# Expert overflow blocks on the vector engine: where the per-expert counts are read from PSUM, and where the slot shift is waited for

A Trainium2 kernel in raw Bass, reviewed for correctness before it was run.

## The reference

~~~python
import math
import jax, jax.numpy as jnp
from jax import lax
import numpy as np
D_MODEL = 1024
BATCH = 1
SEQ = 256
DEPTH = 2
DEC_BATCH = 8
DEC_SEQ = 8
PAST_LEN = 2048
PAGE_SIZE = 128
CHUNK = 128
D_A = D_MODEL // 2
CH_A = 128
G_A = D_A // CH_A
D_B = D_MODEL // 2
EXPAND_B = 128
H_B = D_B // EXPAND_B
DK_B = EXPAND_B
DV_B = D_B // H_B
HGRN_CHUNK = 64
SPLITS = [D_A, D_A, D_B, D_B, D_B, D_B, D_MODEL, D_MODEL]
IN_COLS = sum(SPLITS)
D_FF = ((8 * D_MODEL // 3 + 127) // 128) * 128
N_EXPERTS = 8
TOP_K = 2
N_DENSE = (DEPTH + 1) // 2
N_MOE = DEPTH // 2
EPS = 1e-6
kernel_name = "gmlp_hgrn2_gated_hybrid_step"
def rms_norm(x, g):
    xf = x.astype(jnp.float32)
    y = xf * lax.rsqrt(jnp.mean(xf * xf, axis=-1, keepdims=True) + EPS)
    return (y * g.astype(jnp.float32)).astype(x.dtype)
def layer_norm(x, g, b):
    xf = x.astype(jnp.float32)
    mu = jnp.mean(xf, axis=-1, keepdims=True)
    xc = xf - mu
    y = xc * lax.rsqrt(jnp.mean(xc * xc, axis=-1, keepdims=True) + EPS)
    return (y * g.astype(jnp.float32) + b.astype(jnp.float32)).astype(x.dtype)
def chunk_spatial_gate(u, v, w_s, b_s):
    bsz, L, _ = v.shape
    n = -(-L // CHUNK)
    pad = n * CHUNK - L
    vp = jnp.pad(v, ((0, 0), (0, pad), (0, 0))).reshape(bsz, n, CHUNK, G_A, CH_A)
    w = w_s * jnp.tril(jnp.ones((CHUNK, CHUNK), w_s.dtype))
    mixed = jnp.einsum('gts,bnsgc->bntgc', w, vp) + b_s.T[None, None, :, :, None]
    mixed = mixed.reshape(bsz, n * CHUNK, D_A)[:, :L]
    return u * mixed
def hgrn2_recurrence(q, logf, k, v, s0):
    bsz, L, H, _ = q.shape
    DV = v.shape[-1]
    C = math.gcd(L, HGRN_CHUNK)
    n = L // C
    def to_chunks(t):
        return t.reshape(bsz, n, C, H, t.shape[-1]).swapaxes(0, 1)
    causal = jnp.tril(jnp.ones((C, C), bool))[None, :, :, None, None]
    def step(S, inp):
        qc, gc, kc, vc = inp
        G = jnp.cumsum(gc, axis=1)
        o_inter = jnp.einsum('bthd,bhdv->bthv', qc * jnp.exp(G), S)
        decay = jnp.exp(jnp.where(causal, G[:, :, None] - G[:, None, :], -jnp.inf))
        scores = jnp.einsum('bthd,bshd,btshd->bhts', qc, kc, decay)
        o_intra = jnp.einsum('bhts,bshv->bthv', scores, vc)
        G_last = G[:, -1]
        k_dec = kc * jnp.exp(G_last[:, None] - G)
        S = jnp.exp(G_last)[..., None] * S + jnp.einsum('bshd,bshv->bhdv', k_dec, vc)
        return S, o_inter + o_intra
    S, o = lax.scan(step, s0, (to_chunks(q), to_chunks(logf), to_chunks(k), to_chunks(v)))
    return o.swapaxes(0, 1).reshape(bsz, L, H, DV), S
def token_mixer(xn, s0, lb, w_in, ln_v_g, ln_v_b, w_spatial, b_spatial, hgrn_norm_g,
                w_branch_a, w_branch_b, w_out):
    bsz, L, _ = xn.shape
    z = xn @ w_in
    cuts = list(np.cumsum(SPLITS)[:-1])
    u, v, q, fz, iz, gz, gate_a, gate_b = jnp.split(z, cuts, axis=-1)
    u = jax.nn.gelu(u, approximate=False)
    v = layer_norm(jax.nn.gelu(v, approximate=False), ln_v_g, ln_v_b)
    a = chunk_spatial_gate(u, v, w_spatial, b_spatial)
    logf = jnp.logaddexp(jnp.log(lb), jnp.log1p(-lb) + jax.nn.log_sigmoid(fz.astype(jnp.float32)))
    kf = -jnp.expm1(logf)
    qf = jax.nn.silu(q.astype(jnp.float32))
    shp = (bsz, L, H_B, DK_B)
    o, s_new = hgrn2_recurrence(qf.reshape(shp), logf.reshape(shp), kf.reshape(shp),
                                iz.astype(jnp.float32).reshape(bsz, L, H_B, DV_B), s0)
    o = o * lax.rsqrt(jnp.mean(o * o, axis=-1, keepdims=True) + EPS)
    o = o * hgrn_norm_g.astype(jnp.float32).reshape(H_B, DV_B)
    b = o.reshape(bsz, L, D_B).astype(xn.dtype) * jax.nn.silu(gz)
    merged = jax.nn.sigmoid(gate_a) * (a @ w_branch_a) + jax.nn.sigmoid(gate_b) * (b @ w_branch_b)
    return merged @ w_out, s_new, v
def swiglu(h, w_gate, w_up, w_down):
    return (jax.nn.silu(h @ w_gate) * (h @ w_up)) @ w_down
def moe_swiglu(h, router_w, w_gate, w_up, w_down):
    logits = (h @ router_w).astype(jnp.float32)
    top_v, top_i = lax.top_k(logits, TOP_K)
    gates = jax.nn.softmax(top_v, axis=-1)
    combine = jnp.sum(jax.nn.one_hot(top_i, N_EXPERTS, dtype=jnp.float32) * gates[..., None], axis=-2)
    combine = combine.astype(h.dtype)
    out = jnp.zeros_like(h)
    for e in range(N_EXPERTS):
        out = out + combine[..., e:e + 1] * swiglu(h, w_gate[e], w_up[e], w_down[e])
    return out
def trunk(x, s_in, collect_rows, params):
    (norm_mix_g, w_in, ln_v_g, ln_v_b, w_spatial, b_spatial, lower_bounds, hgrn_norm_g,
     w_branch_a, w_branch_b, w_out, norm_ffn_g, dense_w_gate, dense_w_up, dense_w_down,
     router_w, moe_w_gate, moe_w_up, moe_w_down, final_norm_g) = params
    lb_cum = jnp.cumsum(jax.nn.softmax(lower_bounds.astype(jnp.float32), axis=0), axis=0)
    lb_all = lb_cum - lb_cum[0:1]
    h = x
    states, rows = [], []
    for l in range(DEPTH):
        mix, s_new, v = token_mixer(rms_norm(h, norm_mix_g[l]), s_in[l], lb_all[l], w_in[l],
                                    ln_v_g[l], ln_v_b[l], w_spatial[l], b_spatial[l],
                                    hgrn_norm_g[l], w_branch_a[l], w_branch_b[l], w_out[l])
        h = h + mix
        hn = rms_norm(h, norm_ffn_g[l])
        if l % 2 == 0:
            i = l // 2
            h = h + swiglu(hn, dense_w_gate[i], dense_w_up[i], dense_w_down[i])
        else:
            i = l // 2
            h = h + moe_swiglu(hn, router_w[i], moe_w_gate[i], moe_w_up[i], moe_w_down[i])
        states.append(s_new)
        if collect_rows:
            rows.append(v)
    y = rms_norm(h, final_norm_g)
    new_rows = jnp.stack(rows) if collect_rows else None
    return y, jnp.stack(states), new_rows
def setup_inputs(seed: int = 0) -> dict:
    key = jax.random.key(seed)
    ks = jax.random.split(key, 24)
    f32 = jnp.float32
    def nrm(k, shape, scale):
        return jax.random.normal(k, shape, f32) * scale
    def gain(k, shape):
        return 1.0 + 0.05 * jax.random.normal(k, shape, f32)
    return {
        "x_prompt": nrm(ks[0], (BATCH, SEQ, D_MODEL), 1.0),
        "x_sample": nrm(ks[1], (DEC_BATCH, DEC_SEQ, D_MODEL), 1.0),
        "state_hgrn": nrm(ks[2], (DEPTH, DEC_BATCH, H_B, DK_B, DV_B), 0.5),
        "norm_mix_g": gain(ks[3], (DEPTH, D_MODEL)),
        "w_in": nrm(ks[4], (DEPTH, D_MODEL, IN_COLS), D_MODEL ** -0.5),
        "ln_v_g": gain(ks[5], (DEPTH, D_A)),
        "ln_v_b": nrm(ks[6], (DEPTH, D_A), 0.02),
        "w_spatial": nrm(ks[7], (DEPTH, G_A, CHUNK, CHUNK), CHUNK ** -0.5),
        "b_spatial": gain(ks[8], (DEPTH, G_A, CHUNK)),
        "lower_bounds": nrm(ks[9], (DEPTH, D_B), 0.5),
        "hgrn_norm_g": gain(ks[10], (DEPTH, D_B)),
        "w_branch_a": nrm(ks[11], (DEPTH, D_A, D_MODEL), D_A ** -0.5),
        "w_branch_b": nrm(ks[12], (DEPTH, D_B, D_MODEL), D_B ** -0.5),
        "w_out": nrm(ks[13], (DEPTH, D_MODEL, D_MODEL), D_MODEL ** -0.5),
        "norm_ffn_g": gain(ks[14], (DEPTH, D_MODEL)),
        "dense_w_gate": nrm(ks[15], (N_DENSE, D_MODEL, D_FF), D_MODEL ** -0.5),
        "dense_w_up": nrm(ks[16], (N_DENSE, D_MODEL, D_FF), D_MODEL ** -0.5),
        "dense_w_down": nrm(ks[17], (N_DENSE, D_FF, D_MODEL), D_FF ** -0.5),
        "router_w": nrm(ks[18], (N_MOE, D_MODEL, N_EXPERTS), D_MODEL ** -0.5),
        "moe_w_gate": nrm(ks[19], (N_MOE, N_EXPERTS, D_MODEL, D_FF), D_MODEL ** -0.5),
        "moe_w_up": nrm(ks[20], (N_MOE, N_EXPERTS, D_MODEL, D_FF), D_MODEL ** -0.5),
        "moe_w_down": nrm(ks[21], (N_MOE, N_EXPERTS, D_FF, D_MODEL), D_FF ** -0.5),
        "final_norm_g": gain(ks[22], (D_MODEL,)),
    }
def reference(x_prompt, x_sample, state_hgrn, norm_mix_g, w_in, ln_v_g, ln_v_b, w_spatial,
              b_spatial, lower_bounds, hgrn_norm_g, w_branch_a, w_branch_b, w_out, norm_ffn_g,
              dense_w_gate, dense_w_up, dense_w_down, router_w, moe_w_gate, moe_w_up,
              moe_w_down, final_norm_g):
    params = (norm_mix_g, w_in, ln_v_g, ln_v_b, w_spatial, b_spatial, lower_bounds, hgrn_norm_g,
              w_branch_a, w_branch_b, w_out, norm_ffn_g, dense_w_gate, dense_w_up, dense_w_down,
              router_w, moe_w_gate, moe_w_up, moe_w_down, final_norm_g)
    s_zero = jnp.zeros((DEPTH, x_prompt.shape[0], H_B, DK_B, DV_B), jnp.float32)
    y_prompt, s_prompt, _ = trunk(x_prompt, s_zero, False, params)
    y_sample, s_sample, v_rows = trunk(x_sample, state_hgrn.astype(jnp.float32), True, params)
    new_state_hgrn_prompt = s_prompt.astype(x_prompt.dtype)
    new_state_hgrn_sample = s_sample.astype(state_hgrn.dtype)
    new_state_chunk_v_sample = v_rows
    return (y_prompt, y_sample, new_state_hgrn_prompt, new_state_hgrn_sample, new_state_chunk_v_sample)
_drawn_inputs = setup_inputs
def setup_inputs(seed=0):
    import zlib
    import numpy as np
    out = dict(_drawn_inputs(seed))
    spreads = {}
    factors = {}
    for name, (base, spread) in spreads.items():
        noise = np.random.default_rng([zlib.crc32(name.encode()), seed]).standard_normal(out[name].shape)
        drawn = base * np.exp(spread * noise) if base else spread * noise
        out[name] = __import__('jax').numpy.asarray(drawn.astype(out[name].dtype))
    for name, factor in factors.items():
        out[name] = (out[name] * factor).astype(out[name].dtype)
    return out
~~~

## The kernel before

This version passed the check below.

Parts that the change does not touch are left out, as marked.

~~~python
import concourse.bass as bass
from concourse import mybir
from contextlib import ExitStack
def hybrid_trunk_program(nc, A, OUT):
    F = mybir.dt.float32
    R = mybir.dt.float32r
    I32 = mybir.dt.int32
    U32 = mybir.dt.uint32
    ALU = mybir.AluOpType
    ACT = mybir.ActivationFunctionType
    D = A["x_prompt"].shape[2]
    TP = A["x_prompt"].shape[1]
    NSEQ, LS = A["x_sample"].shape[0], A["x_sample"].shape[1]
    T = TP + NSEQ * LS
    LAYERS = A["w_in"].shape[0]
    KD = D // 128
    DA = A["ln_v_g"].shape[1]
    H = DA // 128
    FF = A["dense_w_gate"].shape[2]
    KF = FF // 128
    NE = A["router_w"].shape[2]
    TOK = [(0, 128), (128, 128), (256, 64)]
    NT = len(TOK)
    CH = 64
    NPC = TP // CH
    PAIRS = TP // 128
    EPS = 1e-6
    LEVELS = [32, 16, 8, 4, 2, 1]
    COL = {"u": 0, "v": DA, "q": 2 * DA, "forget": 3 * DA, "value": 4 * DA, "out_gate": 5 * DA,
           "gate_a": 6 * DA, "gate_b": 6 * DA + D}
    CHUNK = 2048
    SLOTS = 3
    BANKS = 4
# ... lines 34 to 58 left out
    MIX = [("forget", 0), ("forget", 1), ("q", 0), ("q", 1), ("value", 0), ("value", 1), ("v", 0), ("v", 1),
# ... lines 60 to 62 left out
    KCUT = [(0, 8), (8, 8), (16, KF - 16)]
    FFN = [(s, i) for i in range(KF // 2) for s in ("gate", "up")] + \
# ... lines 65 to 90 left out
    NDENSE = len(chunks)
    assert NDENSE % SLOTS == 0
    groups = [(512 * j, min(512, FF - 512 * j)) for j in range(-(-FF // 512))]
    ECH = []
# ... lines 95 to 101 left out
    NEC = len(ECH)
    assert NEC % SLOTS == 0
    NG = len(groups)
    closing = {(s, j): max(i for i, x in enumerate(ECH) if x[0] == s and x[1] == j)
               for s in ("gate", "up") for j in range(NG)}
    CAP = 128
# ... lines 108 to 135 left out
    NROW = 2 * LAYERS * KD + 2 * LAYERS * H
# ... lines 137 to 157 left out
    BLOCKS = -(-T // CAP)
    NMORE = (BLOCKS - 1) * NE
    full = place("more_blocks", [128, NMORE], I32)
    items = place("block_items", [128, NMORE], I32)
    fullf = place("more_blocks_f", [128, 3, NMORE])
    rw = place("router", [128, KD, NE])
    region = at[0]
# ... lines 165 to 172 left out
    V = later("value", [128, NT, DA], F, o); o += 4 * NT * DA
# ... lines 174 to 179 left out
    Z = later("level_product", [128, H, T], F, o); o += W5
    e_at = o
    E = later("level_decay", [128, H, T], F, o); o += W5
    Q = later("query", [128, H, T], F, o); o += W5
    k_at = o
    K = later("key", [128, H, T], F, o); o += W5
    g_at = o
    G = later("log_decay", [128, H, T], F, o); o += W5
    kdt = later("key_decayed_tok", [128, NT, DA], F, o)
    osq = later("out_squares", [128, H, T], F, o); o += 4 * NT * DA
    QE = later("query_decayed", [128, H, T], F, o); o += W5
# ... lines 191 to 218 left out
    Y = later("expert_out", [128, D], F, m_at + 8 * NT * CAP + 4 * T)
# ... lines 220 to 233 left out
    bank = [ctx.enter_context(nc.psum_tensor(f"bank{i}", [128, 512], F)) for i in range(8)]
    def sem(name):
        return ctx.enter_context(nc.semaphore(name))
# ... lines 237 to 347 left out
    columns_ready = sem("slot_and_gate_columns_ready")
    shift_done = sem("slots_shifted")
    MB = mark_after[-1]
    OUTS = [(t, hf_) for t in range(NT) for hf_ in range(2)]
    SUM_BANK = [2, 3, 6, 7, 4, 5]
    ROW_BANK = [0, 1, 2, 3, 5, 6]
    NO = len(OUTS)
# ... lines 355 to 374 left out
    TV = 64 // NSEQ
    NLEV = len(LEVELS)
    SCORES = PAIRS + 1
    NSCORE = sum(SCORES if lv <= LS // 2 else PAIRS for lv in [0] + LEVELS)
# ... lines 379 to 385 left out
    P_MIX, P_FFN, P_LB, P_HG = 0, LAYERS * KD, 2 * LAYERS * KD, 2 * LAYERS * KD + LAYERS * H
# ... lines 387 to 403 left out
    def _(pool):
# ... lines 405 to 427 left out
        link(nc.gpsimd.iota(iota[:], pattern=[[1, 128]], base=0, channel_multiplier=0,
                            allow_small_or_imprecise_dtypes=True))
        link(nc.gpsimd.memset(lmask[:], 0))
        link(nc.gpsimd.affine_select(out=lmask[:, 0, :], in_=lmask[:, 0, :], compare_op=ALU.not_equal, fill=1.0, base=0,
# ... lines 432 to 489 left out
    def _(act):
# ... lines 491 to 502 left out
        def square(n, j):
# ... lines 504 to 510 left out
            fn(sq[:, j % 2, :], h[:, j, :], ACT.Square).then_inc(squared, 1)
        def norm(n, parts=True):
            act.wait_ge(stat_psum, n + 1)
            if n:
# ... lines 515 to 534 left out
        for L in range(LAYERS):
# ... lines 536 to 635 left out
            if L % 2 == 0:
# ... lines 637 to 641 left out
                for i, (sec, part) in enumerate(FFN):
# ... lines 643 to 653 left out
                    if sec == "down" and part % 3 == 2:
                        for j in (0, 1):
                            square(2 * L + 2, 2 * (part // 3) + j)
        norm(2 * LAYERS - 1, parts=False)
        act.wait_ge(pstate_out, 16 * LAYERS)
        act.wait_ge(vrow_out, 16 * LAYERS)
# ... lines 660 to 675 left out
        def high_of(item, i):
# ... lines 677 to 679 left out
            fn(whi[:, i % SLOTS, 0:n], raw[:, i % SLOTS, 0:n], ACT.Copy).then_inc(high_done, 1)
        def expert(item, first, ahead):
            if first:
                for i in range(SLOTS):
                    high_of(item, i)
                expert_in_high(item)
            for i, (kind, j, part, k0, kt, c0, cols) in enumerate(ECH):
                if kind == "gate" and i == closing[(kind, j)]:
# ... lines 688 to 690 left out
                    fn(sge[:, j % 2, 0:cols], bank[2 * (j % 2)][:, 0:cols], ACT.Silu).then_inc(gate_emptied, 1)
                if i + SLOTS < NEC or ahead:
                    high_of(item, i + SLOTS)
                if kind == "up" and i == closing[(kind, j)]:
                    if j:
                        hidden_high(item, j - 1)
                    if j == NG - 1:
                        if ahead:
                            expert_in_high(item + 1)
                        hidden_high(item, j)
# ... lines 701 to 708 left out
        with act.Fori(0, NE - 1) as e:
            expert(e, False, True)
        expert(NE - 1, False, False)
        extra_blocks(act, table_ready, lambda item, n: expert(item, True, False))
        for t, (_, sz) in enumerate(TOK):
            act.wait_ge(fsq_ready, t + 1)
            fn(rf[0:sz, t:t + 1], ssf[0:sz, t:t + 1], ACT.Sqrt, bias=eps_t[0:sz], scale=1.0 / D).then_inc(froot_ready, 1)
    @block.vector
    def _(dve):
# ... lines 718 to 728 left out
        def add_square(n, j):
# ... lines 730 to 734 left out
            else:
                dve.wait_ge(summed, KD * n + j)
                v.tensor_tensor(ssum[:], ssum[:], sq[:, j % 2, :], ALU.add).then_inc(summed, 1)
        def norm(n, parts=True):
            col = (P_FFN if n % 2 else P_MIX) + KD * (n // 2)
            dve.wait_ge(root_ready, n + 1)
# ... lines 741 to 776 left out
        for L in range(LAYERS):
# ... lines 778 to 918 left out
                                         b[:, TP:T].rearrange("p (c t) -> p c t", t=LS),
                                         bsp[:, g, 0:LS].unsqueeze(1).broadcast_to([128, NSEQ, LS]), ALU.add))
                    v.tensor_tensor(u[:, g], u[:, g], t1, ALU.mult).then_inc(a_ready, 1)
                    dve.wait_ge(a_high, H * L + g + 1)
                    v.tensor_tensor(alo[:, g], u[:, g], ahi[:, g].bitcast(F), ALU.subtract).then_inc(a_low, 1)
                if i == 13:
                    for n in range(NPC):
                        dve.wait_ge(upd_psum, NPC * L + n + 1)
                        dst = (S12 if n < 2 else S34)[:, n % 2]
                        if n == 0:
                            v.tensor_copy(dst, bank[4][:].rearrange("p (h v) -> p h v", h=H)).then_inc(state_ready, 1)
                            continue
                        dve.wait_ge(state_ready, NPC * L + n)
                        src = (S12 if n - 1 < 2 else S34)[:, (n - 1) % 2]
                        for hd in range(H):
                            ins = v.scalar_tensor_tensor(out=dst[:, hd], in0=src[:, hd], scalar=el[:, hd, n:n + 1],
                                                         in1=bank[4 + n][:, 128 * hd:128 * hd + 128],
                                                         op0=ALU.mult, op1=ALU.add)
                        ins.then_inc(state_ready, 1)
                if 15 <= i < 15 + H:
                    hd = i - 15
                    if hd:
                        dve.wait_ge(su_psum, H * L + hd)
                    dve.wait_ge(act_emptied, tile[(L, "value", NT - 1)][3])
                    v.tensor_tensor(vex[:], V[0:64, PAIRS, 128 * hd:128 * hd + 128].unsqueeze(1).broadcast_to([64, NSEQ, 128]),
                                    bmask[:].unsqueeze(2).broadcast_to([64, NSEQ, 128]), ALU.mult).then_inc(vex_ready, 1)
                    dve.wait_ge(so_psum, H * L + hd + 1)
                    dve.wait_ge(o_ready, H * L + hd + 1)
                    link(v.tensor_tensor(Q[:, hd, TP:T], Q[:, hd, TP:T], bank[6][:, 0:64], ALU.add))
                    dve.wait_ge(su_psum, H * L + hd + 1)
                    st = s0[hd % 2]
                    for b in range(NSEQ):
                        ins = v.scalar_tensor_tensor(out=st[:, b], in0=st[:, b], scalar=el[:, hd, NPC + b:NPC + b + 1],
                                                     in1=bank[4 + b // 4][:, 128 * (b % 4):128 * (b % 4) + 128],
                                                     op0=ALU.mult, op1=ALU.add)
                    ins.then_inc(s0_ready, 1)
                if i == 19:
                    for hd in range(H):
                        dve.wait_ge(oroot_ready, H * L + hd + 1)
                        link(v.reciprocal(QE[:, hd], QE[:, hd]))
                        link(v.tensor_tensor(Q[:, hd], Q[:, hd], QE[:, hd], ALU.mult))
                        dve.wait_ge(act_emptied, tile[(L, "out_gate", hd)][3])
                        v.scalar_tensor_tensor(out=Q[:, hd], in0=Q[:, hd],
                                               scalar=prm[:, P_HG + H * L + hd:P_HG + H * L + hd + 1],
                                               in1=u[:, hd], op0=ALU.mult, op1=ALU.mult).then_inc(b_ready, 1)
                if i == 20:
                    dve.wait_ge(s0_out[0], 32 * (L + 1))
                    for hd in range(H):
                        dve.wait_ge(b_high, H * L + hd + 1)
                        v.tensor_tensor(blo[:, hd], Q[:, hd], bhi[:, hd].bitcast(F), ALU.subtract).then_inc(b_low, 1)
            add_square(2 * L + 1, KD - 1)
            if L % 2 == 0:
                norm(2 * L + 1)
                for i, (sec, part) in enumerate(FFN):
                    c = first_chunk[(L, "gate")] + i
                    if sec == "up":
                        for j in (0, 1):
                            b = waits_tile(L, sec, 2 * part + j)
                            dve.wait_ge(act_emptied, tile[(L, "gate", 2 * part + j)][3])
                            if part:
                                dve.wait_ge(hid_low, 2 * part)
                            v.tensor_tensor(hf[:, j, :], b[:, 0:T], sg[:, j, :], ALU.mult).then_inc(dve_emptied, 1)
                    if sec == "down" and part % 3 == 2:
                        for j in (0, 1):
                            add_residual(L, sec, 2 * (part // 3) + j)
                    split_low(c + SLOTS)
                    if sec == "up":
                        for j in (0, 1):
                            dve.wait_ge(hid_high, 2 * part + j + 1)
                            v.tensor_tensor(fl[:, 2 * part + j, :], hf[:, j, :], fh[:, 2 * part + j, :].bitcast(F),
                                            ALU.subtract).then_inc(hid_low, 1)
                    if sec == "down" and part % 3 == 2:
                        for j in (2 * (part // 3) - 1, 2 * (part // 3)):
                            if j >= 0:
                                add_square(2 * L + 2, j)
        norm(2 * LAYERS - 1, parts=False)
        for n, (t, hf_) in enumerate(OUTS):
            dve.wait_ge(rows_psum, n + 1)
            v.tensor_copy(acc[0:TOK[t][1], t, 512 * hf_:512 * hf_ + 512], bank[ROW_BANK[n]][0:TOK[t][1], :]).then_inc(
                acc_ready, 1)
        link(v.memset(lg[:], 0.0))
        dve.wait_ge(logit_psum, 1)
        link(v.tensor_copy(lg[:, 0:PAIRS], bank[7][:, 0:PAIRS * NE].rearrange("p (t e) -> p t e", e=NE)))
        v.tensor_copy(lg[0:64, PAIRS], bank[7][0:64, PAIRS * NE:NT * NE]).then_inc(lg_ready, 1)
        dve.wait_ge(lg_ready, 1)
        for t in range(NT):
            ins = v.max(top[:, t], lg[:, t])
        link(ins)
        for t in range(NT):
            ins = v.max_index(topi[:, t], top[:, t], lg[:, t])
        link(ins)
        link(v.tensor_copy(topf[:], topi[:]))
        v.tensor_tensor(g1[:, 0], top[:, :, 1], top[:, :, 0], ALU.subtract).then_inc(top_ready, 1)
        row = iota[:, 0:NE].unsqueeze(1).broadcast_to([128, NT, NE])
        link(v.tensor_tensor(m1[:], row, topf[:, :, 0:1].broadcast_to([128, NT, NE]), ALU.is_equal))
        link(v.tensor_tensor(m2[:], row, topf[:, :, 1:2].broadcast_to([128, NT, NE]), ALU.is_equal))
        v.tensor_tensor(mk[:], m1[:], m2[:], ALU.add).then_inc(chosen_ready, 1)
        dve.wait_ge(gap_top, 1)
        link(v.tensor_scalar(g1[:, 1], g1[:, 0], 1.0, None, ALU.add))
        link(v.reciprocal(g1[:, 2], g1[:, 1]))
        link(v.tensor_tensor(g1[:, 3], g1[:, 0], g1[:, 2], ALU.mult))
        link(v.tensor_tensor(m1[:], m1[:], g1[:, 2].unsqueeze(2).broadcast_to([128, NT, NE]), ALU.mult))
        link(v.tensor_tensor(m2[:], m2[:], g1[:, 3].unsqueeze(2).broadcast_to([128, NT, NE]), ALU.mult))
        link(v.tensor_tensor(cmb[:], m1[:], m2[:], ALU.add))
        link(v.memset(slot[:], -1.0))
        dve.wait_ge(rank_psum, 1)
        dve.wait_ge(chosen_ready, 1)
        link(v.tensor_tensor(slot[:, 0:PAIRS], bank[7][:, 0:PAIRS * NE].rearrange("p (t e) -> p t e", e=NE),
                             mk[:, 0:PAIRS], ALU.mult))
        link(v.tensor_tensor(slot[0:64, PAIRS], bank[7][0:64, PAIRS * NE:NT * NE], mk[0:64, PAIRS], ALU.mult))
        link(v.tensor_scalar(slot[:, 0:PAIRS], slot[:, 0:PAIRS], -1.0, None, ALU.add))
        link(v.tensor_scalar(slot[0:64, PAIRS], slot[0:64, PAIRS], -1.0, None, ALU.add))
        def choose(item, e):
            v.tensor_copy(cslot[:], slot[:, :, bass.ds(e, 1)]).then_inc(columns_ready, 1)
            v.tensor_copy(cgate[:], cmb[:, :, bass.ds(e, 1)]).then_inc(columns_ready, 1)
            dve.wait_ge(columns_ready, 2 * item + 2)
            dve.wait_ge(xg_psum, 2 * item)
            for t, (_, sz) in enumerate(TOK):
                ins = v.tensor_scalar(pick[0:sz, t], iota[0:sz], cslot[0:sz, t:t + 1], None, ALU.is_equal)
            ins.then_inc(pick_ready, 1)
        def choose_weighted(item):
            dve.wait_ge(pickt_psum, item)
            for t, (_, sz) in enumerate(TOK):
                ins = v.tensor_scalar(pickw[0:sz, t], iota[0:sz], cslot[0:sz, t:t + 1], cgate[0:sz, t:t + 1],
                                      ALU.is_equal, ALU.mult)
            ins.then_inc(pickw_ready, 1)
        def expert_in_low(item):
            for hh in range(2):
                dve.wait_ge(xg_high, 2 * item + hh + 1)
                v.tensor_tensor(xel[:, 4 * hh:4 * hh + 4, :].rearrange("p k s -> p (k s)"), bank[6 + hh][:],
                                xeh[:, 4 * hh:4 * hh + 4, :].rearrange("p k s -> p (k s)").bitcast(F),
                                ALU.subtract).then_inc(xg_low, 1)
        def hidden_low(item, j):
            ts = group_tiles(j)
            dve.wait_ge(heh_ready, NG * item + j + 1)
            v.tensor_tensor(hel[:, ts[0]:ts[-1] + 1, :].rearrange("p k s -> p (k s)"), bank[4 + j % 2][:, 0:128 * len(ts)],
                            heh[:, ts[0]:ts[-1] + 1, :].rearrange("p k s -> p (k s)").bitcast(F),
                            ALU.subtract).then_inc(hel_ready, 1)
        def low_of(item, i):
            dve.wait_ge(high_done, NEC * item + (NDENSE + i + 1))
            n = width(i)
            v.tensor_tensor(wlo[:, i % SLOTS, 0:n], raw[:, i % SLOTS, 0:n], whi[:, i % SLOTS, 0:n].bitcast(F),
                            ALU.subtract).then_inc(low_done, 1)
        def expert(item, e, first, ahead):
            if first:
                choose(item, e)
                for i in range(SLOTS):
                    low_of(item, i)
                expert_in_low(item)
                choose_weighted(item)
            for i, (kind, j, part, k0, kt, c0, cols) in enumerate(ECH):
                closed = i == closing.get((kind, j))
                if kind == "up" and closed:
                    dve.wait_ge(pe_mark, NEC * item + (MB + i + 1))
                    dve.wait_ge(gate_emptied, NG * item + (j + 1))
                    v.tensor_tensor(He[:, c0:c0 + cols], bank[1 + 2 * (j % 2)][:, 0:cols], sge[:, j % 2, 0:cols],
                                    ALU.mult).then_inc(he_ready, 1)
                if i + SLOTS < NEC or ahead:
                    low_of(item, i + SLOTS)
                if kind == "up" and closed:
                    if j:
                        hidden_low(item, j - 1)
                    if j == NG - 3 and ahead:
                        choose(item + 1, e + 1)
                    if j == NG - 1:
                        if ahead:
                            expert_in_low(item + 1)
                        hidden_low(item, j)
                if kind == "down" and j == 1 and ahead:
                    choose_weighted(item + 1)
            for n, (t, hf_) in enumerate(OUTS):
                sz = TOK[t][1]
                part = acc[0:sz, t, 512 * hf_:512 * hf_ + 512]
                dve.wait_ge(sum_psum, NO * item + (n + 1))
                v.tensor_tensor(part, part, bank[SUM_BANK[n]][0:sz, :], ALU.add).then_inc(sum_done, 1)
        choose(0, 0)
        expert_in_low(0)
        choose_weighted(0)
        link(v.tensor_copy(fullf[:, 0, 0:NE], bank[7][:, NT * NE:(NT + 1) * NE]))
        for n in range(1, BLOCKS - 1):
            link(v.tensor_scalar(fullf[:, 0, NE * n:NE * n + NE], fullf[:, 0, 0:NE], -float(CAP * n), None, ALU.add))
        link(v.tensor_scalar(fullf[:, 1], fullf[:, 0], float(CAP), None, ALU.is_gt))
        link(v.memset(fullf[:, 0], 1.0))
        link(v.tensor_tensor_scan(fullf[:, 2], fullf[:, 0], fullf[:, 1], float(NE), ALU.mult, ALU.add))
        link(v.tensor_tensor(fullf[:, 2], fullf[:, 2], fullf[:, 1], ALU.subtract))
        link(v.tensor_copy(full[:], fullf[:, 1]))
        v.tensor_copy(items[:], fullf[:, 2]).then_inc(table_ready, 1)
        with dve.Fori(0, NE - 1) as e:
            expert(e, e, False, True)
        expert(NE - 1, NE - 1, False, False)
        dve.wait_ge(table_ready, 1)
        with dve.Fori(0, BLOCKS - 1) as b:
            dve.wait_ge(pick_ready, NE)
            v.tensor_scalar(slot[:], slot[:], -float(CAP), None, ALU.add).then_inc(shift_done, 1)
            dve.wait_ge(shift_done, b + 1)
            with dve.Fori(0, NE) as e:
                n = b * NE + e
                more = dve.value_load(full[0:1, bass.ds(n, 1)], min_val=0, max_val=1)
                item = dve.value_load(items[0:1, bass.ds(n, 1)], min_val=NE, max_val=NE + NMORE)
                with dve.If(more > 0):
                    expert(item, e, True, False)
        dve.wait_ge(gfin_in, 16)
        for t, (_, sz) in enumerate(TOK):
            v.tensor_tensor_reduce(out=He[0:sz, 0:D], in0=acc[0:sz, t], in1=acc[0:sz, t], scale=1.0, scalar=0.0,
                                   op0=ALU.mult, op1=ALU.add, accum_out=ssf[0:sz, t:t + 1]).then_inc(fsq_ready, 1)
            dve.wait_ge(froot_ready, t + 1)
            link(v.reciprocal(rf[0:sz, t:t + 1], rf[0:sz, t:t + 1]))
            v.scalar_tensor_tensor(out=acc[0:sz, t], in0=acc[0:sz, t], scalar=rf[0:sz, t:t + 1], in1=gfin[0:sz],
                                   op0=ALU.mult, op1=ALU.mult).then_inc(fout_ready, 1)
    @block.tensor
    def _(pe):
        mm = nc.tensor.matmul
        def opens(L, sec, t):
            b, _, _, _, prev = tile[(L, sec, t)]
            if prev:
                pe.wait_ge(emptied_sem(tile[prev][2]), tile[prev][3])
            return bank[b]
        def products(L, sec, c, tiles, first, last, mh, ml, k0=0, ready=None):
            _, kt, cols = chunks[c]
            s = c % SLOTS
            pe.wait_ge(low_done, c + 1)
            for n, t in enumerate(tiles):
                b = opens(L, sec, t) if first else bank[tile[(L, sec, t)][0]]
                for k in range(kt):
                    if ready and n == 0:
                        ready(k)
                    w = slice(k * cols + 128 * n, k * cols + 128 * n + 128)
                    mm(b[:, 0:T], whi[:, s, w], mh[:, k0 + k, :], start=first and k == 0, stop=False)
                    mm(b[:, 0:T], whi[:, s, w], ml[:, k0 + k, :], start=False, stop=False)
                    ins = mm(b[:, 0:T], wlo[:, s, w], mh[:, k0 + k, :], start=False, stop=last and k == kt - 1)
                if last or n == len(tiles) - 1:
                    ins.then_inc(pe_mark, 1)
        def row_products(L, sec, c, part):
            s = c % SLOTS
            pe.wait_ge(low_done, c + 1)
            for t, (t0, sz) in enumerate(TOK):
                b = opens(L, sec, t) if part == 0 else bank[tile[(L, sec, t)][0]]
                for k in range(4):
                    w = slice(k * DA, (k + 1) * DA)
                    kk = 4 * part + k
                    mm(b[0:sz, :], xh[:, kk, t0:t0 + sz], whi[:, s, w], start=kk == 0, stop=False)
                    mm(b[0:sz, :], xh[:, kk, t0:t0 + sz], wlo[:, s, w], start=False, stop=False)
                    ins = mm(b[0:sz, :], xl[:, kk, t0:t0 + sz], whi[:, s, w], start=False, stop=kk == KD - 1)
                if part == 1 or t == NT - 1:
                    ins.then_inc(pe_mark, 1)
        def mean_square(n):
            pe.wait_ge(summed, KD * (n + 1))
            mm(bank[4][:, 0:T], ones[:], ssum[:], start=True, stop=True).then_inc(stat_psum, 1)
        pe.wait_ge(consts_ready, 1)
        pe.wait_ge(rows_in, 64)
        nc.tensor.transpose(bank[7][:, 0:NROW], prow[:], ident[0:NROW, 0:NROW]).then_inc(prm_psum, 1)
        pe.wait_ge(x_in[0], 16)
        pe.wait_ge(x_in[1], 16)
        for j in range(KD):
            if j >= 4:
                pe.wait_ge(h_ready, j - 3)
            for t, (t0, sz) in enumerate(TOK):
                ins = nc.tensor.transpose(bank[j % 4][:, t0:t0 + sz], xt[0:sz, t, 128 * j:128 * j + 128],
                                          ident[0:sz, 0:sz])
            ins.then_inc(xt_psum, 1)
        mean_square(0)
        pe.wait_ge(h_ready, KD)
        for L in range(LAYERS):
            if L:
                mean_square(2 * L)
            ns = 2 * L
            def normed(k, ns=ns):
                pe.wait_ge(xh_ready, KD * ns + k + 1)
                pe.wait_ge(xl_ready, KD * ns + k + 1)
            for i, (sec, part) in enumerate(MIX):
                c = base(L) + i
                if sec in ("value", "v"):
                    row_products(L, sec, c, part)
                elif sec == "branch_a":
                    products(L, sec, c, range(4 * part, 4 * part + 4), True, True, ahi, alo,
                             ready=lambda k: (pe.wait_ge(a_low, H * L + k + 1)))
                elif sec == "branch_b":
                    products(L, sec, c, range(4 * part, 4 * part + 4), True, True, bhi, blo,
                             ready=lambda k: (pe.wait_ge(b_low, H * L + k + 1)))
                elif sec == "w_out":
                    products(L, sec, c, (2 * part, 2 * part + 1), True, True, xh, xl,
                             ready=lambda k: (pe.wait_ge(merged_low, KD * L + k + 1)))
                else:
                    products(L, sec, c, (2 * part, 2 * part + 1), True, True, xh, xl,
                             ready=normed if i == 0 else None)
                if i == 0:
                    pe.wait_ge(layer_in, 64 * (L + 1))
                    pe.wait_ge(prm_ready, 1)
                    if L:
                        pe.wait_ge(ostat_psum, H * L)
                        pe.wait_ge(oroot_ready, H * L)
                    for g in range(H):
                        ins = nc.tensor.transpose(bank[7][:, 128 * g:128 * g + 128], wsp[:, g, :], ident[:])
                    ins.then_inc(wst_psum, 1)
                if i == 1:
                    pe.wait_ge(wst_ready, L + 1)
                    for g in range(H):
                        ins = mm(bank[7][0:64, 64 * g:64 * g + 64], r8[:],
                                 wst[0:LS, g, 0:LS].unsqueeze(1).broadcast_to([LS, NSEQ, LS]), start=True, stop=True)
                    ins.then_inc(wsd_psum, 1)
                if i == 5:
                    pe.wait_ge(kdec_ready, L + 1)
                    for t, (t0, sz) in enumerate(TOK):
                        for hd in range(H):
                            ins = nc.tensor.transpose(bank[4 + t][0:sz, 128 * hd:128 * hd + 128], Z[:, hd, t0:t0 + sz], ident[:])
                        ins.then_inc(kdt_psum, 1)
                if 6 <= i < 7 + NLEV:
                    li = i - 6
                    if li == 0:
                        pe.wait_ge(kdt_ready, NT * (L + 1))
                        lhs, rhs = K, Q
# ... lines 1230 to 1234 left out
                    for p in range(SCORES if lv <= LS // 2 else PAIRS):
                        t0, sz = TOK[p]
                        for hd in range(H):
                            ins = mm(bank[4 + p][0:sz, sz * hd:sz * hd + sz], lhs[:, hd, t0:t0 + sz],
                                     rhs[:, hd, t0:t0 + sz], start=True, stop=True)
                        ins.then_inc(score_psum, 1)
                if 9 <= i < 9 + H:
# ... lines 1242 to 1247 left out
                    for t, (t0, sz) in enumerate(TOK):
                        w = wst[:, g, :] if t < PAIRS else wsd[:, g, :]
                        ins = mm(bank[7][:, t0:t0 + sz], vn[0:sz, t, 128 * g:128 * g + 128], w, start=True, stop=True)
                    ins.then_inc(mix_psum, 1)
                if i == 13:
                    pe.wait_ge(score_ready, NSCORE * (L + 1))
                    pe.wait_ge(a_ready, H * (L + 1))
                    for n in range(NPC):
                        p0 = CH * (n % 2)
                        for hd in range(H):
                            cs = slice(128 * hd, 128 * hd + 128)
                            ins = mm(bank[4 + n][:, cs], kdt[p0:p0 + CH, n // 2, cs], V[p0:p0 + CH, n // 2, cs],
                                     start=True, stop=True)
                        ins.then_inc(upd_psum, 1)
                if i == 14:
                    pe.wait_ge(state_ready, NPC * (L + 1))
                    for hd in range(H):
                        b = bank[4 + hd]
                        cs = slice(128 * hd, 128 * hd + 128)
                        for p in range(PAIRS):
                            mm(b[:, 128 * p:128 * p + 128], V[:, p, cs], sc[:, p, hd, :], start=p == 0, stop=False)
                        for n in range(1, NPC):
                            S = (S12 if n - 1 < 2 else S34)[:, (n - 1) % 2]
                            mm(b[:, CH * n:CH * n + CH], S[:, hd], QE[:, hd, CH * n:CH * n + CH], start=False, stop=False)
                        mm(b[:, TP:T], V[0:64, PAIRS, cs], scs[:, hd, :], start=False, stop=True).then_inc(o_psum, 1)
                if 15 <= i < 15 + H:
                    hd = i - 15
# ... lines 1275 to 1281 left out
                    for b in range(NSEQ):
                        ins = mm(bank[6][:, LS * b:LS * b + LS], st[:, b, :], QE[:, hd, TP + LS * b:TP + LS * b + LS],
                                 start=b == 0, stop=b == NSEQ - 1, skip_group_check=True)
                    ins.then_inc(so_psum, 1)
                    pe.wait_ge(vex_ready, H * L + hd + 1)
                    for b in (0, 1):
                        ins = mm(bank[4 + b][:], kdt[0:64, PAIRS, cs], vex[:, 4 * b:4 * b + 4, :], start=True, stop=True)
                    ins.then_inc(su_psum, 1)
                if i == 19:
                    pe.wait_ge(osq_ready, L + 1)
                    for hd in range(H):
                        mm(bank[4 + hd][:, 0:T], ones[:], osq[:, hd, :], start=True, stop=True).then_inc(ostat_psum, 1)
            mean_square(2 * L + 1)
            if L % 2 == 0:
# ... lines 1296 to 1299 left out
                for i, (sec, part) in enumerate(FFN):
# ... lines 1301 to 1306 left out
                    else:
                        products(L, sec, c, (2 * part, 2 * part + 1), True, True, xh, xl,
                                 ready=normed if i == 0 else None)
        for src, psum, ready, before in ((h, rows_psum, acc_ready, None), (xn, hn_psum, hn_ready, acc_ready)):
# ... lines 1311 to 1328 left out
        for t, (_, sz) in enumerate(TOK):
            for q in range(t):
                mm(bank[7][0:sz, NE * t:NE * t + NE], ones[:, 0:sz], mk[:, q, :], start=q == 0, stop=False)
            mm(bank[7][0:sz, NE * t:NE * t + NE], upper[0:sz, 0:sz], mk[0:sz, t, :], start=t == 0, stop=True)
        for t, (_, sz) in enumerate(TOK):
            ins = mm(bank[7][:, NE * NT:NE * NT + NE], ones[0:sz, :], mk[0:sz, t, :], start=t == 0, stop=t == NT - 1)
# ... lines 1335 to 1344 left out
        def hidden_rows_turned(item, j):
# ... lines 1346 to 1350 left out
            ins.then_inc(het_psum, 1)
        def expert(item, first, ahead):
            if first:
                pe.wait_ge(sum_done, NO * item)
                gather(item)
            for i, (kind, j, part, k0, kt, c0, cols) in enumerate(ECH):
                s = i % SLOTS
                pe.wait_ge(low_done, NEC * item + (NDENSE + i + 1))
                if kind != "down":
# ... lines 1360 to 1367 left out
                    for k in range(kt):
# ... lines 1369 to 1371 left out
                        w = slice(k * cols, (k + 1) * cols)
                        mm(b[:, 0:cols], xeh[:, kk, :], whi[:, s, w], start=kk == 0, stop=False)
                        mm(b[:, 0:cols], xeh[:, kk, :], wlo[:, s, w], start=False, stop=False)
                        ins = mm(b[:, 0:cols], xel[:, kk, :], whi[:, s, w], start=False, stop=kk == KD - 1)
                    ins.then_inc(pe_mark, 1)
                    if kind == "up" and i == closing[(kind, j)]:
# ... lines 1378 to 1381 left out
                        if j == NG - 1:
                            if ahead:
                                gather(item + 1)
                            hidden_rows_turned(item, j)
# ... lines 1386 to 1393 left out
                for k in range(kt):
# ... lines 1395 to 1397 left out
                    for hh in range(2):
                        w = slice(k * cols + 512 * hh, k * cols + 512 * hh + 512)
                        mm(bank[hh][:], heh[:, kk, :], whi[:, s, w], start=kk == 0, stop=False)
                        mm(bank[hh][:], heh[:, kk, :], wlo[:, s, w], start=False, stop=False)
                        ins = mm(bank[hh][:], hel[:, kk, :], whi[:, s, w], start=False, stop=kk == KF - 1)
                ins.then_inc(pe_mark, 1)
            pe.wait_ge(pickt_ready, item + 1)
            pe.wait_ge(y_ready, 2 * item + 2)
            pe.wait_ge(he_ready, NG * item + NG)
            pe.wait_ge(hel_ready, NG * item + NG)
            if ahead:
                pe.wait_ge(xg_low, 2 * item + 4)
            for n, (t, hf_) in enumerate(OUTS):
                t0, sz = TOK[t]
                mm(bank[SUM_BANK[n]][0:sz, :], pickt[:, t0:t0 + sz], Y[:, 512 * hf_:512 * hf_ + 512],
                   start=True, stop=True).then_inc(sum_psum, 1)
        pe.wait_ge(hn_ready, NO)
        pe.wait_ge(acc_ready, NO)
        gather(0)
        pe.wait_ge(table_ready, 1)
        with pe.Fori(0, NE - 1) as e:
            expert(e, False, True)
        expert(NE - 1, False, False)
        extra_blocks(pe, table_ready, lambda item, n: expert(item, True, False))
    ctx.close()
_OUTS = {"y_prompt": (1, 256, 1024), "y_sample": (8, 8, 1024), "prompt_state": (2, 1, 4, 128, 128),
         "sample_state": (2, 8, 4, 128, 128), "v_rows": (2, 8, 8, 512)}
def kernel(**inputs):
    import numpy as np
    import concourse.bacc as bacc
    from concourse.bass_utils import run_bass_kernel_spmd
    nc = bacc.Bacc("TRN2", target_bir_lowering=False, num_devices=1)
    arrays, ins, outs = {}, {}, {}
    for name, a in inputs.items():
        arrays["in_" + name] = np.ascontiguousarray(a)
        ins[name] = nc.dram_tensor("in_" + name, a.shape, mybir.dt.float32, kind="ExternalInput").ap()
    for name, shape in _OUTS.items():
        outs[name] = nc.dram_tensor("out_" + name, shape, mybir.dt.float32, kind="ExternalOutput").ap()
# ... lines 1436 to 1439 left out
~~~

## The change

The per-expert token counts that decide whether an expert needs a further 128-slot block are now copied out of bank 7 together with the ranks, before the first gather uses that bank. The wait on the slot shift moves into `choose`, the function that reads the shifted slots. It is passed down as a `shifts` count, zero for the main items and `b + 1` for the extra blocks. A block pass in which no expert overflows then no longer stops for its shift.

~~~diff
--- before.py
+++ after.py
@@ -1025,11 +1025,13 @@
         dve.wait_ge(chosen_ready, 1)
         link(v.tensor_tensor(slot[:, 0:PAIRS], bank[7][:, 0:PAIRS * NE].rearrange("p (t e) -> p t e", e=NE),
                              mk[:, 0:PAIRS], ALU.mult))
         link(v.tensor_tensor(slot[0:64, PAIRS], bank[7][0:64, PAIRS * NE:NT * NE], mk[0:64, PAIRS], ALU.mult))
+        link(v.tensor_copy(fullf[:, 0, 0:NE], bank[7][:, NT * NE:(NT + 1) * NE]))
         link(v.tensor_scalar(slot[:, 0:PAIRS], slot[:, 0:PAIRS], -1.0, None, ALU.add))
         link(v.tensor_scalar(slot[0:64, PAIRS], slot[0:64, PAIRS], -1.0, None, ALU.add))
-        def choose(item, e):
+        def choose(item, e, shifts=0):
+            dve.wait_ge(shift_done, shifts)
             v.tensor_copy(cslot[:], slot[:, :, bass.ds(e, 1)]).then_inc(columns_ready, 1)
             v.tensor_copy(cgate[:], cmb[:, :, bass.ds(e, 1)]).then_inc(columns_ready, 1)
             dve.wait_ge(columns_ready, 2 * item + 2)
             dve.wait_ge(xg_psum, 2 * item)
@@ -1058,11 +1060,11 @@
             dve.wait_ge(high_done, NEC * item + (NDENSE + i + 1))
             n = width(i)
             v.tensor_tensor(wlo[:, i % SLOTS, 0:n], raw[:, i % SLOTS, 0:n], whi[:, i % SLOTS, 0:n].bitcast(F),
                             ALU.subtract).then_inc(low_done, 1)
-        def expert(item, e, first, ahead):
+        def expert(item, e, first, ahead, shifts=0):
             if first:
-                choose(item, e)
+                choose(item, e, shifts)
                 for i in range(SLOTS):
                     low_of(item, i)
                 expert_in_low(item)
                 choose_weighted(item)
@@ -1093,9 +1095,8 @@
                 v.tensor_tensor(part, part, bank[SUM_BANK[n]][0:sz, :], ALU.add).then_inc(sum_done, 1)
         choose(0, 0)
         expert_in_low(0)
         choose_weighted(0)
-        link(v.tensor_copy(fullf[:, 0, 0:NE], bank[7][:, NT * NE:(NT + 1) * NE]))
         for n in range(1, BLOCKS - 1):
             link(v.tensor_scalar(fullf[:, 0, NE * n:NE * n + NE], fullf[:, 0, 0:NE], -float(CAP * n), None, ALU.add))
         link(v.tensor_scalar(fullf[:, 1], fullf[:, 0], float(CAP), None, ALU.is_gt))
         link(v.memset(fullf[:, 0], 1.0))
@@ -1109,15 +1110,14 @@
         dve.wait_ge(table_ready, 1)
         with dve.Fori(0, BLOCKS - 1) as b:
             dve.wait_ge(pick_ready, NE)
             v.tensor_scalar(slot[:], slot[:], -float(CAP), None, ALU.add).then_inc(shift_done, 1)
-            dve.wait_ge(shift_done, b + 1)
             with dve.Fori(0, NE) as e:
                 n = b * NE + e
                 more = dve.value_load(full[0:1, bass.ds(n, 1)], min_val=0, max_val=1)
                 item = dve.value_load(items[0:1, bass.ds(n, 1)], min_val=NE, max_val=NE + NMORE)
                 with dve.If(more > 0):
-                    expert(item, e, True, False)
+                    expert(item, e, True, False, b + 1)
         dve.wait_ge(gfin_in, 16)
         for t, (_, sz) in enumerate(TOK):
             v.tensor_tensor_reduce(out=He[0:sz, 0:D], in0=acc[0:sz, t], in1=acc[0:sz, t], scale=1.0, scalar=0.0,
                                    op0=ALU.mult, op1=ALU.add, accum_out=ssf[0:sz, t:t + 1]).then_inc(fsq_ready, 1)
~~~

## The check

The check is the build for the chip, then a run in the instruction-level simulator with its race detector on. The run must end, and the outputs must be finite and agree with the reference within bounds. The ways it can end:

A. it passes
B. a data race: two accesses to the same memory (SBUF, PSUM or DRAM) that nothing orders, a PSUM bank conflict among them
C. a semaphore race: a wait that different increments can meet, or an increment or clear that is not ordered with a wait and can change what the wait sees
D. deadlock or hang: instructions wait on each other for ever, whether the build finds the cycle, the simulator stops, or the run times out
E. NaN or inf turns up in an output or on the way
F. wrong values: finite, but they differ from the reference by more than the check allows
G. a read of memory that was never written or still holds another tile's data, or an access out of bounds
H. the build refuses the kernel: no space, an operand or instruction that the hardware rules do not allow, or a check of the builder such as low-precision accumulation
I. the chip stops the program with an error

## The review, before the run

**Counts copy.** The old read of `bank[7][:, NT * NE:(NT + 1) * NE]` came after `expert_in_low(0)`. That function consumes `bank[6 + hh][:]`, so the gather had already covered all of bank 7. The table was built from normalised features, far below 128, so `full` was all zero.

The new read follows `dve.wait_ge(rank_psum, 1)`. The only `ins` the tensor engine binds there is the count matmul, so the hidden increment very likely covers the counts. The next writer of bank 7 is `gather(0)`, which needs `pick_ready` from `choose(0, 0)`. The copy is linked before that. `fullf` has its own placed space and nothing touches it in between. Safe.

**Do the extra blocks now run?** There are 320 tokens, top 2 and 8 experts, so the mean is 80 per expert. The earlier version never ran an extra block, so any expert above 128 would have lost tokens and failed. It passed, so no count exceeds 128. `full` stays zero and the `dve.If(more > 0)` body is skipped in all 16 inner trips.

**`wait_ge(shift_done, 0)`.** A wait on zero has precedent: `dve.wait_ge(xg_psum, 2 * item)` with item 0. The main loop and the last main item use the default 0, so they cannot block.

**`b + 1` inside the inner loop and the If.** `b` is already live there through `n = b * NE + e`, and register waits on `item` are common. The trip's shift is issued before the wait is reached, so there is no deadlock.

**Slot read in `choose` against the shift.** Main items: `choose` waits on `columns_ready`, and the block loop waits `pick_ready >= NE`, so those reads precede the first shift. Extra items wait `shift_done >= b + 1`. Safe.

**Shift against shift: least trusted.** `BLOCKS = ceil(320/128) = 3`, so the outer loop makes two trips. Each issues `v.tensor_scalar(slot[:], slot[:], -float(CAP), None, ALU.add).then_inc(shift_done, 1)`, which reads and writes all of `slot`.

Before, trip 0 waited `shift_done >= 1` at once, so trip 1's shift came after trip 0's write had landed. Now the only `shift_done` wait sits in `choose`, inside the If.

Walking it with `full` zero:
- Trip 0: `pick_ready >= 8` is met, the shift issues, and eight inner trips make two `value_load`s each and take no branch.
- Trip 1: `pick_ready >= 8` is still met by the old increments, which precede the first shift. The second shift issues.

No semaphore wait connects the first shift's completion to the second's read and write of `slot`. The `value_load`s read `full` and `items`, and loop branches are sequencer work. Neither waits for the vector datapath.

Being on one engine is not enough. The Trainium skill (VectorE: DVE Perf Modes) says the per-op drain does not make a same-engine read-after-write safe, and that a semaphore is the remedy. The kernel follows that throughout: `link(...)` on each step of the slot and `fullf` chains, `dve.wait_ge(summed, KD * n + j)` before each `ssum` update, and `state_ready` between state steps.

Had any expert overflowed in trip 0, `choose` would have waited for shift 1 and hidden the gap. On these inputs nothing does.

**Numerics.** If the in-order simulator lets both shifts take effect, the outputs are unaffected, because no extra block reads `slot`. The fault shows only as an unordered read-after-write and write-after-write on `slot`.

**Remaining doubt.** The detector might treat the intervening register loads and branches as ordering, or be lenient for one engine. The explicit same-engine waits elsewhere argue against that.

Chances: A 19%, B 73%, C 3%, D 1%, E 0.5%, F 2%, G 0.5%, H 1%, I 0%.

Forecast: B

## The result

The version failed with a data race.

~~~text
RaceCondition: Single-core race (core 0)
READ(slot_of_token_82) without proper synchronization with prior op WRITE(slot_of_token_82) which is DVE instruction #1191, but this READ is only synchronized with DVE instructions through #1184.
Prior Instruction I-4403 : DVE TensorScalarPtr wait:S[pick_ready]>=8 out=[dt.float32@slot_of_token_82_set:[[24, 128], [1, 24]]] in=[dt.float32@slot_of_token_82_set:[[24, 128], [1, 24]], -128] op0=AluOpType.add reverse0=False op1=AluOpType.bypass reverse1=False apply_transpose=False is_tensor_scalar_addr=False is_scalar_tensor_tensor=False is_tensor_tensor_scan=False negate_second_output=False  update:S[slots_shifted]++1
Current Instruction I-4403 : DVE TensorScalarPtr wait:S[pick_ready]>=8 out=[dt.float32@slot_of_token_82_set:[[24, 128], [1, 24]]] in=[dt.float32@slot_of_token_82_set:[[24, 128], [1, 24]], -128] op0=AluOpType.add reverse0=False op1=AluOpType.bypass reverse1=False apply_transpose=False is_tensor_scalar_addr=False is_scalar_tensor_tensor=False is_tensor_tensor_scan=False negate_second_output=False  update:S[slots_shifted]++1
~~~

## The repair

A later version passed the same check. Against the failing version:

~~~diff
--- before.py
+++ after.py
@@ -1104,18 +1104,19 @@
         link(v.tensor_tensor(fullf[:, 2], fullf[:, 2], fullf[:, 1], ALU.subtract))
         link(v.tensor_copy(full[:], fullf[:, 1]))
         v.tensor_copy(items[:], fullf[:, 2]).then_inc(table_ready, 1)
         with dve.Fori(0, NE - 1) as e:
             expert(e, e, False, True)
         expert(NE - 1, NE - 1, False, False)
         dve.wait_ge(table_ready, 1)
         with dve.Fori(0, BLOCKS - 1) as b:
             dve.wait_ge(pick_ready, NE)
+            dve.wait_ge(shift_done, b * 1)
             v.tensor_scalar(slot[:], slot[:], -float(CAP), None, ALU.add).then_inc(shift_done, 1)
             with dve.Fori(0, NE) as e:
                 n = b * NE + e
                 more = dve.value_load(full[0:1, bass.ds(n, 1)], min_val=0, max_val=1)
                 item = dve.value_load(items[0:1, bass.ds(n, 1)], min_val=NE, max_val=NE + NMORE)
                 with dve.If(more > 0):
                     expert(item, e, True, False, b + 1)
         dve.wait_ge(gfin_in, 16)
         for t, (_, sz) in enumerate(TOK):
~~~

## Why

**The fault.** The shift `v.tensor_scalar(slot[:], slot[:], -float(CAP), None, ALU.add).then_inc(shift_done, 1)` reads and writes all of `slot`. It stands directly in the outer loop, outside the `If`. With 320 tokens and `CAP` 128, `BLOCKS` is 3, so `dve.Fori(0, BLOCKS - 1)` makes two trips and issues the shift twice.

The deleted line `dve.wait_ge(shift_done, b + 1)` did two jobs for `slot`. It held the later reads of `slot` in `choose` until the shift had landed, and it held the next trip's shift as well. The change carried only the first job into `choose`, as `dve.wait_ge(shift_done, shifts)`. With a target above zero, that wait is reached only under `with dve.If(more > 0)`; the main items pass it with the default 0.

**How the message comes about.**
- Trip 0: `pick_ready` has reached 8, and the shift is issued. No `If` body runs, so nothing waits on `shift_done`.
- Trip 1: `dve.wait_ge(pick_ready, NE)` is already met by the same eight increments from the main items, all older than the first shift. The second shift is issued.

The message names I-4403 as both prior and current instruction, with `wait:S[pick_ready]>=8` and `update:S[slots_shifted]++1`. The `-128` operand and the 24 elements per partition match `CAP` and `NT * NE`. One instruction run twice in a two-trip loop means the prior is trip 0's shift and the current is trip 1's.

The prior write is DVE instruction #1191. The engine's known synchronisation with itself reaches only #1184, before that write. Sharing an engine did not count as ordering, and neither did the register loads and branches in between.

An extra block in trip 0 would have waited `shift_done >= 1` in `choose`, carrying the synchronisation past that shift. The report therefore also shows that no such body ran in trip 0.

**The repair.** Its one line, `dve.wait_ge(shift_done, b * 1)`, stands before the shift. Trip 0 waits for 0 and passes. Trip 1 waits for 1, which only the first shift's completion can give. This is a real completion wait, so it supplies the missing order for the read and also for the overwrite, which the tool did not report separately. It cures the race rather than hiding it.

No deadlock arises: in trip 1 the awaited increment belongs to an instruction already issued by the same engine. The wait `b + 1` in `choose` remains and still orders the shift before the reads of an extra block. For the next trip's shift and the reads in `choose`, both waits together do what the deleted line did. The last shift is waited for on `shift_done` only if an extra block runs in trip 1, and nothing printed after the loop reads `slot`.

**What is not at fault.** The moved line `link(v.tensor_copy(fullf[:, 0, 0:NE], bank[7][:, NT * NE:(NT + 1) * NE]))` and the `shifts` parameters are unchanged by the repair, and the repaired version passed. By the printed lines, the move also corrects an older defect: the earlier position read bank 7 after `expert_in_low(0)`, which consumes all of that bank as gathered features, so the table held features instead of counts.

**What is not settled.** The printed evidence does not say which instruction #1184 is, or what the numbers between it and #1191 are. Restoring the old wait after the shift should also clear the report. That is not run with the moved copy.

## On a chip

As far as the code shows, only the checker objects. The shifts are unordered only when no expert overflows in trip 0; a count above 256 is also above 128, so no extra block then runs in trip 1, and no printed line reads `slot` afterwards. The pattern is still unsafe in general: the Trainium skill, "VectorE: DVE Perf Modes", reports stale same-engine reads measured on trn2 without a semaphore, though whether the register loads and branches between these two shifts would hide it is not run.

## The review in hindsight

The forecast was right, and so was the cause. The deciding step was "Now the only `shift_done` wait sits in `choose`, inside the If", followed by walking both trips with the branch not taken and noticing that `pick_ready >= 8` is met by increments older than the first shift. The message shows exactly that pair.

One link was asserted without a line: "Neither waits for the vector datapath", said of the register loads and branches. Their implementation is not printed. The report bears the claim out for the detector, since synchronisation stops at #1184, before the write at #1191.

The review argued the unchanged outputs from "no extra block reads `slot`", which it had shown for these inputs. The table lines settle it for every input: `full` for the second block tests count minus 128 against 128, so a second extra block implies a first one, whose `choose` waits for the first shift.

## What to carry to other kernels

When a semaphore wait moves into a helper or under a condition, list every later access that the old wait ordered, including the same instruction's next loop trip. Then walk the path on which the condition is false. An in-place update of the same tile in a loop reads what its own previous trip wrote, and being on one vector engine did not count as ordering here. On a semaphore that only counts up, a target already met in one trip, such as `pick_ready >= 8`, orders nothing new in a later trip.
